# A change to a kernel

A Trainium2 kernel in Tile. Each change is traced through the code before it is run; then its result is given, and at the end why.

## The reference

~~~python
import numpy as np
def setup_inputs():
    B, N = 8, 2176
    return {
        "a": np.random.randn(B, N, N).astype(np.float32),
        "b": np.random.randn(B, N, N).astype(np.float32),
    }
def reference(a, b):
    prod = np.matmul(a, b)
    traces = np.diagonal(prod, axis1=1, axis2=2).sum(axis=-1)
    return traces.astype(np.float32)
import numpy as _np_drawn
_drawn = setup_inputs
def setup_inputs():
    _np_drawn.random.seed(228853995)
    return _drawn()
~~~

## The kernel

This version passes the check below.

~~~python
from contextlib import ExitStack
import concourse.bass as bass
import concourse.tile as tile
from concourse import mybir
from concourse.ordered_engine_set import OrderedEngineSet
from concourse._compat import with_exitstack
class Counted:
    def __init__(self, nc, name):
        self.sem, self.count = nc.alloc_semaphore(name), 0
    def by(self, ins, n=1):
        ins.then_inc(self.sem, n)
        self.count += n
        return self.count
@with_exitstack
def kernel_body(
    ctx: ExitStack,
    tc: tile.TileContext,
    a: bass.AP,
    b: bass.AP,
    out: bass.AP,
):
    nc = tc.nc
    P = 128
    BATCH, N, N2 = a.shape
    assert N == N2 and N % P == 0
    NT = N // P
    SIX, FIVE = 6, 5
    TWICE = 2 * SIX
    assert TWICE + FIVE == NT
    LAST = BATCH - 1
    FIRST = 2
    bf16 = mybir.dt.bfloat16
    f32 = mybir.dt.float32
    MUL, ADD = mybir.AluOpType.mult, mybir.AluOpType.add
    SLOTS = 3
    ON_TENSOR, TAKEN, CLOSE = 4, 5, 6
    SHARE = N - ON_TENSOR * P
    def sbuf(name, shape, dtype):
        return nc.alloc_sbuf_tensor(name, shape, dtype).ap()
    def psum(name, shape):
        return nc.alloc_psum_tensor(name, shape, f32).ap()
    at = sbuf("at", [P, NT, N], bf16)
    a_six = sbuf("a_six", [P, TWICE, N], bf16)
    rows_b = sbuf("rows_b", [P, NT, N], bf16)
    five, b_six = rows_b[:, 0:FIVE, :], rows_b[:, FIVE:, :]
    identity32 = sbuf("identity32", [P, P], f32)
    identity16 = sbuf("identity16", [P, P], bf16)
    ones = sbuf("ones", [P, 1], f32)
    sums = sbuf("sums", [P, TAKEN * BATCH], f32)
    late = sbuf("late", [P, 8], f32)
    diagonal = sbuf("diagonal", [P, P], bf16)
    result = sbuf("result", [P, BATCH], f32)
    slots = [psum(f"aT{k}", [P, 8, P]) for k in range(SLOTS)]
    trace_ps = psum("trace", [P, 4 * P])[:, 0:P]
    total = psum("total", [P, 4 * P])[0:1, 0:TAKEN * BATCH]
    groups = [(0, SIX, FIVE), (SIX * P, SIX, FIVE + SIX), (TWICE * P, FIVE, 0)]
    def tiles_of(rows, start, m):
        words = rows.bitcast(f32)
        dst = at[:, :, start:start + P * m].rearrange("q v (p r) -> q v p r", r=m)
        pairs, singles = [], []
        for first, bm, v in groups:
            if bm % 2 == 0:
                for t in range(bm // 2):
                    pairs.append((v + 2 * t, first // 2 + t, bm // 2))
            else:
                singles += [(v + r, first + r, bm) for r in range(bm)]
        for v, c0, step in pairs:
            yield (
                [(f32, r, words[:, r, c0:c0 + step * (P - 1) + 1:step]) for r in range(m)],
                dst[:, v:v + 2, :, :],
                lambda ps: ps[:, 0:m, :].bitcast(bf16).rearrange("q r (p s) -> q s p r", s=2),
            )
        each = 16 // m
        for at0 in range(0, len(singles), each):
            some = singles[at0:at0 + each]
            yield (
                [
                    (bf16, n * m + r, rows[:, r, c0:c0 + step * (P - 1) + 1:step])
                    for n, (_, c0, step) in enumerate(some) for r in range(m)
                ],
                dst[:, some[0][0]:some[0][0] + len(some), :, :],
                lambda ps, k=len(some): ps.bitcast(bf16).rearrange("q a b -> q (a b)")[
                    :, 0:k * m * P
                ].rearrange("q (n r p) -> q n p r", r=m, p=P),
            )
    six_tiles = [
        t for g in range(2)
        for t in tiles_of(a_six[:, g * SIX:(g + 1) * SIX, :], g * SIX * P, SIX)
    ]
    five_tiles = list(tiles_of(five, TWICE * P, FIVE))
    tiles = five_tiles + six_tiles
    EACH, HEAD = len(tiles), len(five_tiles)
    NECK = HEAD + len(six_tiles) // 2
    on_vector = [n for n in range(EACH) if n % 4 == 3]
    on_scalar = [n for n in range(EACH) if n not in on_vector]
    assert HEAD - 1 in on_vector and on_scalar[-1] == EACH - 1
    UPTO_HEAD = 1 + on_vector.index(HEAD - 1)
    def flat(t):
        return t.rearrange("p r k -> p (r k)")
    def six(src):
        return src[0:TWICE * P, :].rearrange("(g p r) k -> p g (r k)", g=2, r=SIX)
    def rows_of(src, start, m, r0, r1):
        return src[start:start + P * m, :].rearrange("(p r) k -> p (r k)", r=m)[:, r0 * N:r1 * N]
    by_twos = "p (g r) k -> p g (r k)"
    class Piece:
        def __init__(self, v0, v1, lo=0, hi=N):
            self.v0, self.v1, self.lo, self.hi = v0, v1, lo, hi
            start, m, base = next(g for g in groups if g[2] <= v0 < g[2] + g[1])
            r0, r1 = v0 - base, v1 - base
            assert r1 <= m and (v1 - v0 == 1 or (lo, hi) == (0, N))
            self.dst = flat(rows_b[:, v0:v1, :])[:, lo:hi + (v1 - v0 - 1) * N]
            src = b[LAST, start:start + P * m, :].rearrange("(p r) k -> p (r k)", r=m)
            self.src = src[:, r0 * N + lo:(r1 - 1) * N + hi]
    END = NT - 1
    pieces = [
        Piece(0, 5), Piece(5, 9), Piece(9, 11), Piece(11, 13), Piece(13, 14), Piece(14, 15),
        Piece(15, 16), Piece(END, NT, 6 * P, N), Piece(END, NT, 2 * P, 6 * P), Piece(END, NT, 0, 2 * P),
    ]
    whole = [piece for piece in pieces if piece.v1 < NT]
    long, middle, short = pieces[len(whole):]
    def counted(name):
        return Counted(nc, name)
    def semaphore(name):
        return nc.alloc_semaphore(name)
    d_a6, d_a5, d_b6, d_b5 = (counted(f"load_{x}") for x in ("a6", "a5", "b6", "b5"))
    d_a12, d_row = counted("load_a12"), counted("load_row")
    d_late = [counted(f"late{n}") for n in range(len(pieces))]
    zeros, ready, rounded = counted("zeros"), counted("ready"), counted("rounded")
    moved, clear = semaphore("moved"), semaphore("clear")
    for_scalar, for_vector = semaphore("for_scalar"), semaphore("for_vector")
    free = [semaphore(f"free{k}") for k in range(SLOTS)]
    uses = [len(range(k, EACH, SLOTS)) for k in range(SLOTS)]
    landed = semaphore("landed")
    scalar_done, vector_done = counted("scalar_done"), counted("vector_done")
    product, added = counted("product"), counted("added")
    parts, summed, resulted = counted("parts"), counted("summed"), counted("resulted")
    stored = counted("stored")
    gp, act, sp, dve, pe = nc.gpsimd, nc.scalar, nc.sync, nc.vector, nc.tensor
    words = flat(b_six[:, 0:2 * FIRST, :].bitcast(f32))
    def fetch(count, dst, src):
        count.by(gp.dma_start(out=dst, in_=src), 16)
    for r, issuer in enumerate((act, sp)):
        load = issuer.dma_start(
            out=words[:, r * N:(r + 1) * N], in_=rows_of(a[0], TWICE * P, FIVE, r, r + 1),
        )
        tc.no_tile_sem_insts.add(load.ins.name)
        d_row.by(load, 16)
    tc.close()
    tc.compile()
    fetch(d_a5, flat(five[:, FIRST:, :]), rows_of(a[0], TWICE * P, FIVE, FIRST, FIVE))
    fetch(d_a6, a_six.rearrange(by_twos, g=2), six(a[0]))
    for k in range(SLOTS):
        sp.sem_inc(free[k], 1 + uses[k])
    sp.sem_inc(clear)
    for n in range(BATCH):
        sp.wait_ge(d_a5.sem, 16 * (n + 1))
        if n == 0:
            sp.wait_ge(rounded.sem, 1)
        sp.sem_inc(moved)
        sp.wait_ge(d_a6.sem, 16 * (n + 1))
        sp.sem_inc(moved)
        if n == LAST:
            sp.wait_ge(d_a12.sem, 16)
        sp.sem_inc(moved)
    for k, piece in enumerate(whole):
        sp.wait_ge(d_late[k].sem, 16)
        sp.sem_inc(landed, piece.v1 - piece.v0)
    for n in range(BATCH):
        if n == 0:
            gp.wait_ge(zeros.sem, 2)
            for t in (identity32, identity16):
                ready.by(gp.affine_select(
                    out=t, in_=t, compare_op=mybir.AluOpType.not_equal, fill=1.0, base=0,
                    pattern=[[-1, P]], channel_multiplier=1,
                ))
        else:
            gp.wait_ge(product.sem, 2 * n - 1)
            fetch(d_a5, flat(five), rows_of(a[n], TWICE * P, FIVE, 0, FIVE))
            gp.wait_ge(scalar_done.sem, n)
            if n < LAST:
                fetch(d_a6, a_six.rearrange(by_twos, g=2), six(a[n]))
            else:
                for g, load in enumerate((d_a6, d_a12)):
                    fetch(
                        load, flat(a_six[:, g * SIX:(g + 1) * SIX, :]),
                        rows_of(a[n], g * SIX * P, SIX, 0, SIX),
                    )
        gp.wait_ge(for_vector, len(on_vector) * n + UPTO_HEAD)
        if n < LAST:
            fetch(d_b5, flat(five), rows_of(b[n], TWICE * P, FIVE, 0, FIVE))
            if n:
                gp.wait_ge(product.sem, 2 * n)
            fetch(d_b6, b_six.rearrange(by_twos, g=2), six(b[n]))
            continue
        for k, piece in enumerate(pieces):
            if k == 1:
                gp.wait_ge(product.sem, 2 * n)
            fetch(d_late[k], piece.dst, piece.src)
    act.wait_ge(d_row.sem, 16 * FIRST)
    rounded.by(act.copy(out=flat(five[:, 0:FIRST, :]), in_=words))
    with nc.Fori(0, BATCH, engines=OrderedEngineSet([act.engine])):
        act.wait_ge(clear, 1).then_inc(clear, -1)
        for k, t in enumerate(on_scalar):
            _, dst, view = tiles[t]
            act.wait_ge(for_scalar, 1 + k)
            ins = act.copy(out=dst, in_=view(slots[t % SLOTS]))
            ins.then_inc(free[t % SLOTS] if t != on_scalar[-1] else scalar_done.sem, 1)
        act.wait_ge(for_scalar, len(on_scalar)).then_inc(for_scalar, -len(on_scalar))
    ready.by(dve.memset(ones, 1.0))
    for t in (identity32, identity16):
        zeros.by(dve.memset(t, 0.0))
    zeros.by(dve.memset(diagonal, 0.0))
    dve.memset(sums, 0.0)
    def multiply_reduce(x, y, acc, out=None):
        return dve.tensor_tensor_reduce(
            out=x if out is None else out, in0=x, in1=y, scale=1.0, scalar=0.0,
            op0=MUL, op1=ADD, accum_out=acc,
        )
    once = nc.alloc_register(dve.engine, "once")
    dve.reg_mov(once, 1)
    with nc.Fori(
        0, dve.snap(once, min_val=1, max_val=BATCH), engines=OrderedEngineSet([dve.engine]),
        hint_back_edge=True,
    ):
        for n in range(BATCH):
            for k, t in enumerate(on_vector):
                _, dst, view = tiles[t]
                if k == 0 and n:
                    dve.wait_ge(product.sem, 2 * n).then_inc(clear, 1)
                dve.wait_ge(for_vector, len(on_vector) * n + k + 1)
                ins = dve.tensor_copy(out=dst, in_=view(slots[t % SLOTS]))
                if t != on_vector[-1]:
                    ins.then_inc(free[t % SLOTS], 1)
                else:
                    vector_done.by(ins)
            dve.wait_ge(vector_done.sem, n + 1).then_inc(free[on_vector[-1] % SLOTS], 1)
            dve.wait_ge(scalar_done.sem, n + 1).then_inc(free[on_scalar[-1] % SLOTS], 1)
            if n == LAST:
                continue
            for k, (load, t, v0) in enumerate(((d_b5, five, 0), (d_b6, b_six, FIVE))):
                dve.wait_ge(load.sem, 16 * (n + 1))
                product.by(multiply_reduce(
                    flat(at[:, v0:v0 + t.shape[1], :]), flat(t), sums[:, TAKEN * n + k:TAKEN * n + k + 1],
                ))
        taken = TAKEN * LAST
        for k, piece in enumerate(pieces):
            if piece is middle:
                continue
            if piece is whole[-1]:
                dve.wait_ge(parts.sem, k)
                parts.by(dve.reduce_sum(
                    out=sums[:, taken:taken + 1], in_=late[:, 0:k], axis=mybir.AxisListType.X,
                ))
            place = {whole[-1]: 1, long: 2, short: 3}.get(piece)
            acc = late[:, k:k + 1] if place is None else sums[:, taken + place:taken + place + 1]
            end = piece.hi if piece is short else N - CLOSE * P if piece is long else SHARE
            dve.wait_ge(d_late[k].sem, 16)
            x, y = (t[:, piece.v0:piece.v1, piece.lo:end] for t in (at, rows_b))
            parts.by(multiply_reduce(x, y, acc))
        dve.wait_ge(added.sem, 1)
        parts.by(multiply_reduce(identity32, trace_ps, sums[:, taken + 4:], out=diagonal))
        dve.wait_ge(summed.sem, 1)
        resulted.by(dve.reduce_sum(
            out=result[:1, :], in_=total.rearrange("o (b n) -> o b n", n=TAKEN),
            axis=mybir.AxisListType.X,
        ))
    alone = OrderedEngineSet([pe.engine])
    with nc.Fori(0, 2, engines=alone) as turn:
        fork = nc.cur_bb
        pe.br_eq(turn, 1, on_true="close", on_false="stream")
        with nc.body("close", valid_engines=alone):
            last = on_scalar[-1] % SLOTS
            pe.wait_ge(free[last], 1 + uses[last])
            pe.matmul(trace_ps, diagonal, diagonal, start=True, stop=False)
            x, y = flat(at), flat(rows_b)
            with nc.Fori(SHARE, SHARE + END * N, N, engines=alone) as first:
                pe.wait_ge(landed, 1).then_inc(landed, -1)
                for c in range(ON_TENSOR):
                    block = bass.ds(first + c * P, P)
                    pe.matmul(trace_ps, x[:, block], y[:, block], start=False, stop=False)
            for k, piece in enumerate(pieces):
                if piece in (long, middle):
                    pe.wait_ge(d_late[k].sem, 16)
                    for c in range(N - CLOSE * P if piece is long else piece.lo, piece.hi, P):
                        block = slice(END * N + c, END * N + c + P)
                        ins = pe.matmul(
                            trace_ps, x[:, block], y[:, block],
                            start=False, stop=piece is middle and c + P == piece.hi,
                        )
            added.by(ins)
            pe.br("meet")
        with nc.body("stream", valid_engines=alone):
            pe.wait_ge(ready.sem, 3)
            with nc.Fori(0, BATCH, engines=alone, hint_back_edge=True):
                for n, (moves, _, _) in enumerate(tiles):
                    use, k = divmod(n, SLOTS)
                    ps = slots[k]
                    if n == 0:
                        pe.wait_ge(moved, 1)
                    if use:
                        pe.wait_ge(free[k], 1 + use)
                    else:
                        pe.wait_ge(free[k], 1 + uses[k]).then_inc(free[k], -uses[k])
                    if n == HEAD:
                        pe.wait_ge(moved, 2)
                    elif n == NECK:
                        pe.wait_ge(moved, 3).then_inc(moved, -3)
                    for dtype, place, src in moves:
                        if dtype == f32:
                            last = pe.transpose(ps[:, place, :], src, identity32)
                        else:
                            ps16 = ps.bitcast(bf16).rearrange("q a b -> q (a b)")
                            last = pe.transpose(ps16[:, place * P:(place + 1) * P], src, identity16)
                    last.then_inc(for_vector if n in on_vector else for_scalar, 1)
            pe.br("meet")
        nc.switch_bb("meet", parent=fork)
    pe.wait_ge(parts.sem, len(whole) + 4)
    summed.by(pe.matmul(total, ones, sums, start=True, stop=True))
    sp.wait_ge(resulted.sem, 1)
    stored.by(sp.dma_start(
        out=out.rearrange("(a b) -> a b", a=1), in_=result[:1, :],
    ), 16)
    sp.wait_ge(stored.sem, 16)
_INS = ['a', 'b']
_OUTS = [((8,), 'float32')]
def kernel(**inputs):
    import numpy as _np
    import concourse.bacc as _bacc
    import concourse.tile as _tile
    from concourse import mybir as _mybir
    from concourse.bass_utils import run_bass_kernel_spmd as _run
    nc = _bacc.Bacc("TRN2", target_bir_lowering=False, num_devices=1)
    arrays, args = {}, []
    for name in _INS:
        a = _np.ascontiguousarray(inputs[name])
        if a.dtype.kind in "iu":
            a = a.astype(_np.int64)
        arrays[f"in_{name}_dram"] = a
        args.append(nc.dram_tensor(f"in_{name}_dram", a.shape, _mybir.dt.from_np(a.dtype), kind="ExternalInput").ap())
    for i, (shape, dtype) in enumerate(_OUTS):
        dt = _mybir.dt.from_np(_np.dtype(dtype))
        args.append(nc.dram_tensor(f"out_{i}_dram", shape, dt, kind="ExternalOutput").ap())
    with _tile.TileContext(nc) as tc:
        kernel_body(tc, *args)
    r = _run(nc, [arrays], core_ids=[0])
    got = tuple(r.results[0][f"out_{i}_dram"] for i in range(len(_OUTS)))
    return got[0]
~~~

## The check

Each version is built for the chip and then run in the instruction-level simulator with its race detector on. The run must end, and the outputs must be finite and agree with the reference within bounds. A version can fail by a data race, a semaphore race, a deadlock, NaN or inf, wrong values, a read of memory that it has not written, or a refusal by the build. The simulator fills memory that was never written with NaN and refuses most reads of bytes that still belong to an earlier tile. Tile gives a tile its slot at its first write; tiles of one tag take their slots in the order in which the code first writes them, while other ready work may be reordered; a deadlock over slots is found when the kernel is built.

## Change 1, to the kernel above

~~~diff
--- before.py
+++ after.py
@@ -123,6 +123,8 @@
     def semaphore(name):
         return nc.alloc_semaphore(name)
     d_a6, d_a5, d_b6, d_b5 = (counted(f"load_{x}") for x in ("a6", "a5", "b6", "b5"))
+    mark = sbuf("mark", [P, 16 * 16], bf16)
+    d_mark = counted("load_mark")
     d_a12, d_row = counted("load_a12"), counted("load_row")
     d_late = [counted(f"late{n}") for n in range(len(pieces))]
     zeros, ready, rounded = counted("zeros"), counted("ready"), counted("rounded")
@@ -191,6 +193,9 @@
             if n:
                 gp.wait_ge(product.sem, 2 * n)
             fetch(d_b6, b_six.rearrange(by_twos, g=2), six(b[n]))
+            if n == 0:
+                for k in range(1, 16):
+                    fetch(d_mark, mark[0:k, 0:16 * k], b[n, 0:k, 0:16 * k])
             continue
         for k, piece in enumerate(pieces):
             if k == 1:
~~~

### Trace

1. Hunk by hunk.
   - Hunk 1 adds an SBUF tensor `mark`, [128, 256] bf16, 512 bytes per partition, and a counted semaphore `d_mark`.
   - Hunk 2 adds, on the gpsimd queue, in batch n = 0 only and after `fetch(d_b6, ...)`, fifteen fetches from `b[0, 0:k, 0:16 * k]` into `mark[0:k, 0:16 * k]`, k = 1..15.

2. Does the space fit? Per partition: `at` 17·2176·2 = 73984, `rows_b` 73984 and `a_six` 12·2176·2 = 52224, giving 200192. The small tensors are 512 + 256 + 4 + 160 + 32 + 256 + 32 = 1252, so the old total is 201444. With 512 more it is 201956. The usable space is about 208 KiB = 212992. About 11 KB remain, so the allocation is not refused. PSUM is untouched.

3. Are the operands legal? For k = 1 the destination is [1, 16] bf16 and the source [1, 16] fp32. For k = 8 they are [8, 128], and for k = 15 [15, 240]. The column bound is 240 ≤ 256 and the row bound 15 ≤ 128; the source has 2176 of each. Each DMA casts fp32 to bf16, which the issuer `gp` (software descriptors) may do, as the other `fetch` calls do with fp32 sources. Partitions come from dim 0 only and the last dim is contiguous. Each DMA writes one run per row, 120 runs over all fifteen, a small descriptor load.

4. Can the new semaphore hang or confuse anything? `fetch` calls `count.by(..., 16)`, so `d_mark` climbs to 240. No line waits on `d_mark.sem`, and no line clears it. The semaphores that other engines wait on keep their increments and thresholds. There is no wait that different increments could meet wrongly, and none that stays unmet.

5. Do the new DMAs disturb the result? `mark` is a separate allocation that no instruction reads. The source `b` is only read everywhere. The queue then goes on to n = 1, `gp.wait_ge(product.sem, 1)`, which depends on `d_b5` and not on the marks. `sums`, `late` and `result` are computed from the same bytes as before, so NaN, wrong values and unwritten reads find no path here.

6. Are the fifteen writes ordered with each other? The first trip writes `mark[0:1, 0:16]`. The second writes `mark[0:2, 0:32]`, which contains the whole first rectangle. A middle trip, k = 8, writes `mark[0:8, 0:128]` over the k = 7 rectangle [0:7, 0:112]. The last, k = 15, writes [0:15, 0:240] over everything before it. Each rectangle therefore overlaps all its predecessors, and `mark[0, 0:16]` is written fifteen times.

7. Which line could separate them? The loop body is `fetch(d_mark, mark[0:k, 0:16 * k], b[n, 0:k, 0:16 * k])` and nothing else. `fetch` expands to `gp.dma_start(...)` followed by `then_inc`, with no wait. `tc.close()` and `tc.compile()` were called earlier, and these are raw `nc` tensors, so nothing shown supplies a wait for this stretch; the passing code writes its own by hand throughout.

8. Does sharing the gpsimd queue order them? The Trainium skill's page "DMA: Bandwidth & Descriptors" says that two DMAs through one engine start in order but that the earlier is not guaranteed to have finished writing when the later completes, and that nothing orders DMAs across the 16 engines. It leaves the completion semaphore as the only ordering. The same page gives k consecutive engines from a moving cursor, with an exception for some direct copies; unless that exception applies, transfers of 1, 2, 3, ... partitions put row 0 on differing engines. The write-write pair on `mark[0, 0:16]` is unordered.

9. Does equal data excuse it? Every rectangle maps `mark[p, c]` to `b[0, p, c]`, so every overlapping write stores the same rounded value. The final bytes would agree under any order. The check asks about accesses that nothing orders, though, and two DMA writes of the same bytes are such a pair whatever their values.

10. Do other DMAs on this queue already overlap unordered in the unchanged part? `five` is refetched only after `product` or `for_vector` waits, which follow waits on the earlier load. The late pieces cover disjoint rows and columns: the last row splits at 2·P and 6·P. The new loop is the only unordered overlap.

11. Weighing: space, shapes, casts, semaphores and the numerical path hold. The fault is the overlap of the k = 1 and k = 2 writes to `mark`, present on every run because no wait exists between them. The remaining doubt is whether the detector takes same-queue writes as ordered. The forecast is a data race reported at the second `mark` fetch.

Verdict before the run: it fails with a data race (chance of passing: 22 in 100).

### Result

The version failed with a data race.

~~~text
RaceCondition: Single-core race (core 0)
WRITE(mark) without proper synchronization with prior op WRITE(mark) that updates load_mark to 16, but this WRITE only waited on load_mark >= 0. Both are SDMA packets (numbered per (queue, engine) ring, over the whole run, in the order their producers registered them): prior is packets on SWDGE queue 0 (qPoolDynamic) engines 0,1,2,3,4,5,6,7,8,9,10,11,12,13,14,15 (#4 on engine 0); current is packets on SWDGE queue 0 (qPoolDynamic) engines 0,1 (#5 on engine 0): the two DMAs spray these bytes over their engines differently (or the simulator does not know which engine moves which byte of one of th [cut]
Prior Instruction I-157 :  PL DMACopy out=[dt.bfloat16@mark_set:[[256, 1], [1, 16], [1, 1]]] in=[dt.float32@in_b_dram_set:[[1, 16], [1, 1], [1, 1]]] queue=qPoolDynamic mode=Copy oob_is_err=True cce_op=AluOpType.bypass single_packet=False ant_dge_precooked=False  update:S[load_mark]+=16
Current Instruction I-158 :  PL DMACopy out=[dt.bfloat16@mark_set:[[256, 2], [1, 32]]] in=[dt.float32@in_b_dram_set:[[2176, 2], [1, 32]]] queue=qPoolDynamic mode=Copy oob_is_err=True cce_op=AluOpType.bypass single_packet=False ant_dge_precooked=False  update:S[load_mark]+=16
~~~

## Trying a fix

Steps 6 to 8 found this fault. I-157 is the k = 1 fetch, which takes `load_mark` to 16; I-158 is the k = 2 fetch over the same bytes, having waited only for 0. The message is cut after that. Each trip needs the previous one's full count.

~~~diff
--- before.py
+++ after.py
@@ -197,4 +197,5 @@
                 for k in range(1, 16):
                     fetch(d_mark, mark[0:k, 0:16 * k], b[n, 0:k, 0:16 * k])
+                    gp.wait_ge(d_mark.sem, 16 * k)
             continue
         for k, piece in enumerate(pieces):
~~~

After trip k the semaphore has been raised by exactly 16 * k, so each wait is reachable and every rectangle has landed before the next is issued. Nothing lowers `d_mark`, whose last value is 240. The waits hold back the batch 1 fetches on the gpsimd queue, but no mark DMA depends on another engine, so no cycle arises. What remains is a second fault that the first report hid, which seems unlikely since `mark` has no reader. Chance of passing: 94 in 100.

The patched version passed the check.

The run confirms that a wait on each mark DMA's full count cures the race; the patched version was not run on a chip. All fifteen nested fetches stay. Given up is the overlap of these DMAs with each other and with the batch 1 fetches behind them on the queue. The wait after k = 15 orders no pair of mark writes and is more than needed.

## Why change 1 failed

The deciding rule is in the Trainium skill's page "DMA: Bandwidth & Descriptors": only the full completion count shows that data has landed. Before the change nothing wrote `mark`, and hand-written waits ordered the reuse of the load buffers.

On a chip the result would not be harmed: nothing reads `mark`, and each overlapping write carries the same value from `b[0, p, c]`. The unordered writes are real there, but only the checker objects. A chip was not run.

The trace in hindsight. The trace's forecast was right, and steps 6 to 8 decided it. Step 8 is false in "transfers of 1, 2, 3, ... partitions put row 0 on differing engines" as it concerns k = 1: the message shows the row split as `[1, 16], [1, 1]` over all 16 engines, not on one engine from the cursor. Step 3's "one run per row, 120 runs" is likewise false for k = 1, which goes out as 16 one-element pieces, making 135 if the other rows stay whole. The space total of 201956 bytes recounts correctly and holds for the patched version too. Step 11's doubt, whether same-queue writes count as ordered, is settled for this pair: they do not count as ordered. The message gives the differing spread over the engines as its reason, but even within one ring a write after an earlier write is not ordered. Step 9 rightly held that equal data does not excuse the pair in this check.

To carry over. When a loop of DMAs into one buffer is added, intersect the destinations of its trips and, where two overlap, look for a wait on the earlier DMA's full count before the later one is issued; one shared queue does not order two writes, whether their bytes go over the same engines or different ones.
